# A change to a kernel

A Trainium2 kernel in Tile. Each change is traced through the code before it is run; then its result is given, and at the end why.

## The inputs

From the reference program:

~~~python
D_MODEL = 1024
BATCH = 1
SEQ = 1024
DEPTH = 2
N_HEADS = 16
HEAD_DIM = D_MODEL // N_HEADS
HD = N_HEADS * HEAD_DIM
ROT_DIM = HEAD_DIM // 4
ROPE_THETA = 500000.0
Q_BLOCK = 128
N_KV_GROUPS = 2
HEADS_PER_GROUP = N_HEADS // N_KV_GROUPS
CMP_LEN = 32
CMP_STRIDE = 16
CMP_HIDDEN = 256
SLC_LEN = 64
SLC_TOPK = 16
WIN = 512
D_FF = 2816
CONV_W = 3
N_A_LAYERS = (DEPTH + 1) // 2
N_B_LAYERS = DEPTH // 2
RMS_EPS = 1e-6
NEG = -1e30
FORCED_SCORE = 1e6
FORGET_BIAS = 3.0
kernel_name = "yoco_fox_nsa_convffn"
_drawn_inputs = setup_inputs
def setup_inputs(seed: int = 0) -> dict:
    key = jax.random.key(seed)
    ks = jax.random.split(key, 32)
    f32 = jnp.float32
    nrm = lambda k, shape, s: jax.random.normal(k, shape, f32) * s
    gain = lambda k, shape: 1.0 + 0.02 * jax.random.normal(k, shape, f32)
    D, F, G = D_MODEL, D_FF, N_KV_GROUPS
    return {
        "x": jax.random.normal(ks[0], (BATCH, SEQ, D), f32),
        "positions": jnp.broadcast_to(jnp.arange(SEQ, dtype=jnp.int32), (BATCH, SEQ)),
        "a_norm": gain(ks[1], (N_A_LAYERS, D)),
        "a_w_in": nrm(ks[2], (N_A_LAYERS, D, 3 * HD + N_HEADS), D ** -0.5),
        "a_b_f": FORGET_BIAS + 0.1 * jax.random.normal(ks[3], (N_A_LAYERS, N_HEADS), f32),
        "a_q_gain": gain(ks[4], (N_A_LAYERS, HEAD_DIM)),
        "a_k_gain": gain(ks[5], (N_A_LAYERS, HEAD_DIM)),
        "a_w_out": nrm(ks[6], (N_A_LAYERS, HD, D), HD ** -0.5),
        "kv_norm": gain(ks[7], (D,)),
        "kv_w": nrm(ks[8], (D, 6 * G * HEAD_DIM), D ** -0.5),
        "kc_pe": nrm(ks[9], (CMP_LEN, HEAD_DIM), 0.02),
        "vc_pe": nrm(ks[10], (CMP_LEN, HEAD_DIM), 0.02),
        "kc_w1": nrm(ks[11], (CMP_LEN * HEAD_DIM, CMP_HIDDEN), (CMP_LEN * HEAD_DIM) ** -0.5),
        "kc_w2": nrm(ks[12], (CMP_HIDDEN, HEAD_DIM), CMP_HIDDEN ** -0.5),
        "vc_w1": nrm(ks[13], (CMP_LEN * HEAD_DIM, CMP_HIDDEN), (CMP_LEN * HEAD_DIM) ** -0.5),
        "vc_w2": nrm(ks[14], (CMP_HIDDEN, HEAD_DIM), CMP_HIDDEN ** -0.5),
        "kc_gain": gain(ks[15], (HEAD_DIM,)),
        "ks_gain": gain(ks[16], (HEAD_DIM,)),
        "kw_gain": gain(ks[17], (HEAD_DIM,)),
        "b_norm": gain(ks[18], (N_B_LAYERS, D)),
        "b_w_in": nrm(ks[19], (N_B_LAYERS, D, HD + 3 * N_HEADS), D ** -0.5),
        "b_b_gate": nrm(ks[20], (N_B_LAYERS, 3 * N_HEADS), 0.01),
        "b_q_gain": gain(ks[21], (N_B_LAYERS, HEAD_DIM)),
        "b_w_out": nrm(ks[22], (N_B_LAYERS, HD, D), HD ** -0.5),
        "f_norm": gain(ks[23], (DEPTH, D)),
        "f_w_up": nrm(ks[24], (DEPTH, D, 2 * F), D ** -0.5),
        "f_conv_w": nrm(ks[25], (DEPTH, CONV_W, 2 * F), CONV_W ** -0.5),
        "f_conv_b": nrm(ks[26], (DEPTH, 2 * F), 0.01),
        "f_w_down": nrm(ks[27], (DEPTH, F, D), F ** -0.5),
    }
def setup_inputs(seed=0):
    import zlib
    import numpy as np
    out = dict(_drawn_inputs(seed))
    spreads = {}
    factors = {'a_norm': 4.803,
     'a_q_gain': 8.0,
     'a_k_gain': 8.0,
     'kv_norm': 8.0,
     'kc_pe': 8.0,
     'vc_pe': 58.699,
     'kc_gain': 8.0,
     'ks_gain': 8.0,
     'kw_gain': 8.0,
     'b_norm': 8.0,
     'b_b_gate': 59.015,
     'b_q_gain': 8.0,
     'f_norm': 2.794,
     'f_conv_b': 5.599}
    for name, (base, spread) in spreads.items():
        noise = np.random.default_rng([zlib.crc32(name.encode()), seed]).standard_normal(out[name].shape)
        drawn = base * np.exp(spread * noise) if base else spread * noise
        out[name] = __import__('jax').numpy.asarray(drawn.astype(out[name].dtype))
    for name, factor in factors.items():
        out[name] = (out[name] * factor).astype(out[name].dtype)
    return out
~~~

## The kernel

This version passes the check below. Parts that the changes do not touch are left out, as marked.

~~~python
import math
from contextlib import ExitStack
import concourse.bass as bass
from concourse import mybir
FT = mybir.dt.float32
FR = mybir.dt.float32r
BF = mybir.dt.bfloat16
I32 = mybir.dt.int32
AF = mybir.ActivationFunctionType
OP = mybir.AluOpType
AX = mybir.AxisListType
PSUM = bass.MemoryType.PSUM
DRAM = bass.MemoryType.DRAM
P = 128
T = 1024
D = 1024
NT = T // P
ND = D // P
H = 16
HD = 64
G = 2
F = 2816
# ... lines 23 to 25 left out
NCMP = (T - 32) // 16 + 1
# ... lines 27 to 37 left out
REACH = {"PE": {"DVE": .2, "ACT": .2}, "ACT": {"PE": .27, "DVE": .14, "POOL": .16}, "DVE": {"PE": .26, "ACT": .13, "POOL": .18},
         "POOL": {"PE": .16, "DVE": .13, "ACT": .14}}
DMA = 2.2
PLAN = {
    "fox": dict(F=1e3, R=-1, M=.5, E=-1, N=1, K=-2, H=-.5, L=-1, V=2, G=-5, spread=.5, wo=3),
    "nsa": dict(F=1e3, R=-3, M=-.5, D=-5, K=.5, H=-2, L=.5, V=2, J=-1, G=2, spread=.5, wo=3, cmp=1),
}
class Buf:
# ... lines 46 to 54 stand in the diff
        self.ready, self.waits, self.then = 0.0, 0, []
# ... lines 56 to 63 stand in the diff
        return b
    def add(self, eng, dur, u, kind, fn, after=(), takes=(), uses=()):
        t = Task(eng, dur, u + self.plan.get(kind, 0), fn, takes, (*takes, *uses))
        for b in t.uses:
            b.left += 1
        for a in after:
            a.then.append(t)
            t.waits += 1
        self.tasks.append(t)
        return t
    def chain(self, u, steps, after=(), takes=(), uses=(), ready=0.0):
        for eng, dur, kind, fn in steps:
            t = self.add(eng, dur, u, kind, fn, after, takes, uses)
            t.ready, ready = ready, 0.0
            after, takes, uses = [t], (), (*takes, *uses)
        return t
    def start(self, t, free):
# ... lines 81 to 91 stand in the diff
        ready = {e: [t for t in self.tasks if t.eng == e and not t.waits] for e in free}
        for _ in self.tasks:
            best = None
            for e, l in ready.items():
                c = [(at, t) for t in l for at in [self.start(t, free[e])] if at is not None]
                if c:
                    first = min(at for at, _ in c)
                    at, _, t = min(((at, t.prio, t) for at, t in c if at <= first), key=lambda x: x[1])
                    if best is None or at < best[0]:
                        best = at, t
# ... lines 102 to 109 stand in the diff
            end += DMA if t.eng == "SP" else 0
            for b in t.uses:
                b.left -= 1
                b.free = max(b.free, end)
            for n in t.then:
                n.waits -= 1
                n.ready = max(n.ready, end + (REACH.get(t.eng, {}).get(n.eng, 0) if t.eng != n.eng else 0))
                if not n.waits:
                    ready[n.eng].append(n)
class Sum:
    def __init__(self, room):
        self.room, self.tasks, self.n = room, [], 0
    def rooms(self):
        return dict(uses=[self.room]) if self.tasks else dict(takes=[self.room])
# ... lines 124 to 126 left out
def f32(ap):
    return ap.bitcast(FT)
class Trunk:
    def __init__(self, tc, A):
        self.tc, self.nc, self.A = tc, tc.nc, A
    def pool(self, name, bufs=1, side=None, space=None):
        kw = {"space": space} if space is not None else {}
        if space is not DRAM:
            kw["reuse_waits"] = "tile"
        return self.tc.tile_pool(name=name, bufs=bufs, side=side, **kw)
    def mm3(self, out, a, b, start, stop):
        mm = self.nc.tensor.matmul
        mm(out, a[0], b[0], start=start, stop=False)
        mm(out, a[0], b[1], start=False, stop=False)
        mm(out, a[1], b[0], start=False, stop=stop)
    def split(self, src, hi, lo, lo_eng=None):
        nc = self.nc
        nc.scalar.copy(hi, src)
        (lo_eng or nc.vector).tensor_tensor(lo, src, f32(hi), op=OP.subtract)
    def pcopy(self, out, src):
        self.nc.gpsimd.tensor_scalar(out, src, 1.0, 0.0, op0=OP.mult, op1=OP.add)
# ... lines 148 to 162 left out
        nc, A = self.nc, self.A
# ... lines 164 to 196 left out
        ps = pp.tile([P, 512], FT, name="ps_t", tag="ps_t")
# ... lines 198 to 203 left out
        return [p.tile(shape, FR, name=f"{name}_{x}", tag=f"w{tag}_{x}") for x in "hl"]
    def wraw(self, shape):
        return self.wp.tile(shape, FT, name="w_raw", tag="w_raw")
    def wblock(self, lp, parts, engines=None):
# ... lines 208 to 233 left out
    def xk(self, xT, x, n, k, m=None):
        w = ND // len(xT[x][n])
        return xT[x][n][k // w][:, k % w if m is None else slice(k % w, k % w + m)]
    def xcol(self, xT, x, i, k, m=None):
        return self.xk(xT, x, i // 4, k, m)[..., i % 4 * P:(i % 4 + 1) * P]
    def norm_T(self, sp, ptile, src, i, xT, gain=None, tag="nt_xg", bufs=2, eng=None):
        self.norm_rows(sp.tile([P, D], FT, name="nt_xg", tag=tag, bufs=bufs), sp, src, gain, eng)(ptile, xT, i)
    def norm_rows(self, xg, sp, src, gain=None, eng=None):
        nc = self.nc
        eng = eng or nc.vector
        ss = sp.tile([P, 1], FT, name="nt_ss", bufs=2)
        nc.scalar.activation(xg, src, AF.Square, accum_out=ss)
        r = self.rstd(sp, ss, 1, 1.0 / D)
        if gain is not None:
            if eng is nc.vector:
                eng.scalar_tensor_tensor(xg, src, r, gain, op0=OP.mult, op1=OP.mult)
            else:
                eng.tensor_scalar(xg, src, r, 1.0, op0=OP.mult, op1=OP.mult)
                eng.tensor_tensor(xg, xg, gain, op=OP.mult)
        else:
            eng.tensor_scalar(xg, src, r, 1.0, op0=OP.mult, op1=OP.mult)
        return lambda ptile, xT, i: self.T_split(ptile, xg, xT, i)
# ... lines 256 to 264 left out
    def fox_in(self, xT, qT, kT, vS, extras):
        nc, A = self.nc, self.A
        w_in = A["a_w_in"][0]
        with self.pool("fi_s", 2) as sp, self.pool("fi_w", 3) as wp, \
# ... lines 269 to 275 left out
            ptile = lambda: pp.tile([P, 512], FT, name="ps_t", tag="ps_t")
# ... lines 277 to 290 left out
                    ps = pm.tile([P, 512], FT, name="ps_m")
# ... lines 292 to 326 left out
                ps = pp.tile([P, 4, P], FT, name="ps_t", tag="ps_t")
# ... lines 328 to 351 left out
            order = [0, 2, 1, 3, 4, 5]
# ... lines 353 to 365 left out
                    ps = pm.tile([P, 512], FT, name="ps_m")
# ... lines 367 to 374 left out
            for _ in beside:
                pass
# ... lines 377 to 379 left out
        ss = sp.tile([P, n], FT, name="hn_ss")
        nc.vector.tensor_reduce(ss, o, axis=AX.X, op=OP.add)
        r = self.rstd(sp, ss, n, 1.0 / HD)
        nc.vector.tensor_tensor(o, ps, r[:, :, None].to_broadcast([P, n, HD]), op=OP.mult)
# ... lines 384 to 398 stand in the diff
        sm = {}
        def scores():
            for m in ("nm", "ss", "rs"):
                sm[m] = self.ap_o.tile([P, 2], FT, name=m, bufs=8)
            masks = [m for z, (r, _) in enumerate(rows) for m in product(ps.t, z, r)]
            for out, mask, stop in masks:
                nc.tensor.matmul(out, self.identb, mask, start=False, stop=stop)
        a = F.add("PE", cols / 2400, u, "R", scores, after=load, takes=[ps], uses=uses)
        if joint:
            a = F.add("DVE", .066 + 1.0417e-3 * sum(n for _, n in rows), u, "M", lambda: nc.vector.tensor_reduce(
                sm["nm"], joint(ps.t), axis=AX.X, op=OP.max, negate=True), after=[a], uses=[ps])
        done = []
        for z, (r, n) in enumerate(rows):
            c = slice(z, z + 1)
            b = a if joint else F.add("DVE", .066 + 1.0417e-3 * n, u, "M", lambda z=z, c=c: nc.vector.tensor_reduce(
                sm["nm"][:, c], src(ps.t, z), axis=AX.X, op=OP.max, negate=True), after=[a], uses=[ps])
# ... lines 415 to 423 left out
    def key_tasks(self, u, x, blocks, v, pv, c0, after, uses, then=None, then_after=(), then_uses=()):
        F, nc = self.flow, self.nc
        n = len(blocks) * P
        t, p2 = F.buf("t"), F.buf("p2")
        def turn():
            for r, b in enumerate(blocks):
                nc.tensor.transpose(t.t[:, r * P:(r + 1) * P], b(), self.ident)
        def product():
            first, last = pv.step()
# ... lines 433 to 441 left out
        rooms = pv.rooms()
        rooms["uses"] = [*rooms.get("uses", ()), p2, *then_uses]
        pv.tasks.append(F.add("PE", .006 + n / 1200 + (.44 if then else 0), u + 1 + x, "V", product, after=[l, *then_after, *pv.tasks[:1]], **rooms))
    def join_tasks(self, u, out, pv, heads, n, after, takes, uses):
        nc = self.nc
        half = lambda a: slice(a * HD, (a + 1) * HD)
        def copy():
            for a in heads:
                nc.scalar.copy(out(a)[half(a)], pv(a)[half(1 - a)])
        def add():
            for a in heads:
                nc.vector.tensor_tensor(out(a)[half(a)], pv(a)[half(a)], out(a)[half(a)], op=OP.add)
        return self.flow.chain(u, [("ACT", (.052 + .8333e-3 * n) * len(heads), "J", copy),
                                   ("DVE", (.07 + 1.0417e-3 * n) * len(heads), "J", add)], after, takes, uses)
    def fox_heads(self, p):
        self.hp = p
        self.qbs = [p.tile([66, 512], FR, name=f"qb{n}", bufs=1) for n in range(4)]
# ... lines 459 to 478 stand in the diff
                    p, a = divmod(h, 2)
                    n = 512 * (g + 1)
                    ql = slice(512 * g, n)
                    qk, vb = F.buf("qk"), F.buf("v4")
                    ld = lambda out, src: ("SP", .06, "Q", lambda: nc.sync.dma_start(out(), src))
                    loaded = F.chain(u, [
                        ld(lambda qk=qk: f32(qk.t[0]), qT[p, a, :, ql]),
                        *[ld(lambda x=x, n=n, qk=qk: f32(qk.t[2][x * HD:(x + 1) * HD, :n]), kT[p, a, :HD, :n]) for x in range(2)],
                        ld(lambda qk=qk: f32(qk.t[1][:HD]), qT[p, a, :HD, ql]),
# ... lines 488 to 490 left out
                    def product(ps, z, r, g=g, qk=qk):
                        qa, qb, ka, kb = qk.t
# ... lines 493 to 495 left out
                        for lo in range(0, n, 512):
                            cl = slice(lo, min(n, lo + 512))
# ... lines 498 to 502 left out
                    rows = []
                    width = lambda r: (4 * g + r + 1) * P
                    for rs in [[r] for r in range(4)] if g else [[0, 1], [2, 3]]:
                        rs = [(r, width(r)) for r in rs]
                        rows += self.row_tasks(u, rs, product, sum(2 * n + 140 + (260 if n == P else 0) for _, n in rs),
                                               lambda ps, z, rs=rs: ps[:, 512 * z:512 * z + rs[z][1]],
                                               lambda r, n, pts=pts: pts[r].t[:, :n], pts, [loaded], [qk])
                    pv = Sum(F.buf("v"))
                    nj = 4 * g + 4
                    for j in range(nj):
                        r0 = max(0, j - 4 * g)
# ... lines 514 to 561 stand in the diff
        for k, (load, head, tail) in enumerate(steps):
            raw = F.buf("raw")
            out.append(F.chain(k * F.plan["wo"], [("SP", .06, "Q", lambda f=load, b=raw: f(b.t)), ("ACT", .947, "W", lambda f=head, b=raw: f(b.t)),
                                                  ("POOL", 2.303, "W", lambda f=tail, b=raw: f(b.t))], takes=[raw]))
        return out
    def wout_tiles(self, lp, w):
        nc = self.nc
        tiles = []
        for k in range(8):
            p = self.wp if k < 3 else lp
            tiles.append([p.tile([P, D], FR, name=f"wo_{x}", tag=f"wg_{x}" if k < 3 else f"wo{k}_{x}") for x in "hl"])
        def steps(k):
            h, l = tiles[k]
# ... lines 575 to 641 stand in the diff
        st = {}
        def square():
            if begin:
                begin()
            st["ss"] = self.ap_o.tile([P, 1], FT, name="nt_ss", bufs=2)
            nc.scalar.activation(xg.t, x.t, AF.Square, accum_out=st["ss"])
        def scale():
            nc.vector.scalar_tensor_tensor(xg.t, x.t, self.rstd(self.ap_o, st["ss"], 1, 1.0 / D), g.t, op0=OP.mult, op1=OP.mult)
        load = F.add("SP", .06, u, "Q", lambda: nc.sync.dma_start(x.t, src), after, [x])
        load = F.add("SP", .06, u, "Q", lambda: self.gain_row(g.t, gain), [load], [g])
        d = F.chain(u, [("ACT", 1.09, "Q", square), ("DVE", 2.5, "Q", scale)], [load], [xg], [x, g])
        for c in (0, 4):
            ps = F.buf("t")
            def turn(c=c, ps=ps):
                for k in range(4):
                    nc.tensor.transpose(ps.t[:, k * P:(k + 1) * P], xg.t[:, (c + k) * P:(c + k + 1) * P], self.ident)
            t = F.add("PE", .44, u, "F", turn, after=[d], takes=[ps], uses=[xg])
            src4 = lambda ps=ps: ps.t.rearrange("p (k t) -> p k t", t=P)
            hi, lo = (lambda x=x, c=c: self.xcol(xT, x, i, c, 4) for x in range(2))
# ... lines 661 to 667 stand in the diff
        CH = 2
        with self.pool("ff_w", 3) as wp, self.pool("ff_a", 3) as ap, self.pool("ff_pu", 3, space=PSUM) as pu, \
                self.pool("ff_pd", 2, space=PSUM) as pd:
            def up(f):
                accs = []
                ws = []
                for s in range(2):
                    w = self.wraw([P, ND, P])
# ... lines 676 to 678 left out
                    self.split(w, wh, wl, nc.gpsimd)
                    ws.append((wh, wl, pu.tile([P, T], FT, name="ps_u", tag="ps_u")))
                w = wp.tile([P, D], FT, name="wd_raw", tag="wd_raw", bufs=1)
                nc.sync.dma_start(w, w_dn[f * P:(f + 1) * P, :])
                end = f == NF - 1
                down_weights = self.wtile(0, None, [P, D], "wd") if end else [wp.tile([P, D], FR, name=f"wd_{x}", bufs=3) for x in "hl"]
                self.split(w, *down_weights, nc.gpsimd)
                order = [(s, n) for s in range(2) for n in range(2)]
# ... lines 687 to 693 stand in the diff
                        self.mm3(ps[:, cl], (wh[:, k], wl[:, k]), [self.xk(xT, x, n, k) for x in range(2)], k == 0, k == ND - 1)
                    if s not in seen:
                        seen.add(s)
                        continue
                    c = s * NF + f
                    acc = ap.tile([P, T], FT, name="acc", tag="acc", bufs=4)
                    nc.scalar.activation(acc, ps, AF.Identity, bias=cb[:, c:c + 1], scale=cw[2][:, c:c + 1])
                    for j, sh in ((1, 1), (0, 2)):
                        nc.vector.scalar_tensor_tensor(acc[:, sh:], ps[:, :T - sh], cw[j][:, c:c + 1], acc[:, sh:],
# ... lines 703 to 707 left out
                gh, gl = (ap.tile([P, T], FR, name=f"g{x}", tag="acc" if end else f"g{x}", bufs=4 if end else 3) for x in "hl")
                self.split(ga, gh, gl)
                return (gh, gl), down_weights
            def down(ch, last):
                for i in range(NT):
                    tl = slice(i * P, (i + 1) * P)
                    for c in range(2):
                        cl = slice(c * 512, (c + 1) * 512)
                        ps = pd.tile([P, 512], FT, name="ps_d", tag="ps_d")
                        for n, (g, w) in enumerate(ch):
                            self.mm3(ps, (g[0][:, tl], g[1][:, tl]), (w[0][:, cl], w[1][:, cl]), n == 0, n == len(ch) - 1)
                        nc.vector.tensor_tensor(h[i][:, cl], ps, h[i][:, cl], op=OP.add)
                    if last and out is not None:
# ... lines 721 to 728 stand in the diff
                cur = []
                for n, f in enumerate(fs):
                    cur.append(up(f))
                    if pend and n == (len(fs) - 1 if m == len(chunks) - 1 else 0):
# ... lines 733 to 735 left out
    def rope_tables(self, cp, tp, pp):
        nc, A = self.nc, self.A
# ... lines 738 to 742 left out
        ps = pp.tile([P, 512], FT, name="ps_t", tag="ps_t")
# ... lines 744 to 755 left out
        shape = [P, NT + 1, 8]
        ang = tp.tile(shape, FT, name="ang")
        nc.vector.tensor_tensor(ang, p9[:, :, None].to_broadcast(shape), inv[:, None, :].to_broadcast(shape), op=OP.mult)
        self.turns = []
        yield
        for name, turn, shift in (("sin", 0.0, 0.0), ("cos", 0.25, math.pi / 2)):
# ... lines 762 to 781 left out
    def rotate(self, sp, x, i, n, p=P, turn=None):
# ... lines 783 to 804 left out
        nc, A = self.nc, self.A
# ... lines 806 to 821 left out
                ps = pm.tile([P, 512], FT, name="ps_m")
# ... lines 823 to 826 left out
                ps = pt.tile([P, 512], FT, name="ps_t", tag="ps_t")
# ... lines 828 to 857 left out
                raw = sp.tile([P, 256], FT, name="raw", tag="raw", bufs=2)
# ... lines 859 to 861 left out
                def turn(i, raw):
                    pr = pt.tile([P, 2, P], FT, name="ps_t", tag="ps_t")
                    for c in range(2):
                        nc.tensor.transpose(pr[:, c], raw[:, c * P:(c + 1) * P], self.ident)
                    for c, n in enumerate(("kc", "vc")):
                        for g in range(G):
                            rows = slice(g * HD, (g + 1) * HD)
                            t0 = g * T + i * P
                            nc.scalar.copy(R[n][:HD, t0:t0 + P], pr[rows, c])
                            e = 1 if t0 == 0 else 0
                            nc.vector.tensor_copy(R[n][HD:, t0 + e - 1:t0 + P - 1], pr[rows, c, e:])
# ... lines 873 to 895 left out
                def turn():
                    for k in range(4):
                        nc.tensor.transpose(ps()[:, k * P:(k + 1) * P], q[:, k * P:(k + 1) * P], self.ident)
# ... lines 899 to 902 left out
                return [("PE", .44, "F", turn), ("ACT", .478, "Q", lambda: nc.scalar.activation(hi(), ps(), AF.Copy, scale=gq)),
                        ("DVE", .602, "Q", lambda: nc.vector.scalar_tensor_tensor(lo(), ps(), gq, f32(hi()), op0=OP.mult, op1=OP.subtract)),
                        ("SP", .24, "Q", store)]
            def spill_here(q, i, b):
                ps = pt.tile([P, 512], FT, name="ps_t", tag="ps_t")
                hi, lo = (sp.tile([P, 512], FR, name=f"sp_{x}", bufs=1) for x in "hl")
# ... lines 909 to 939 left out
    def compress_steps(self, kv, sp, wp, cc, pt, pc, pe, R, gain):
        nc, A = self.nc, self.A
# ... lines 942 to 944 left out
        for c in ("kc", "vc"):
# ... lines 946 to 983 left out
                pr = pt.tile([P, 2, P], FT, name="ps_t", tag="ps_t")
# ... lines 985 to 995 left out
            def second(c=c):
# ... lines 997 to 1005 left out
                else:
                    for g in range(G):
                        src = po[g * HD:g * HD + NCMP, :HD]
                        for a in range(2):
                            v = kv["vc"][g][a]
                            self.pcopy(v, self.zero.to_broadcast([P, P]))
                            rows = slice(a * HD, a * HD + NCMP)
# ... lines 1013 to 1017 left out
            ps = pt.tile([P, 512], FT, name="ps_t", tag="ps_t")
# ... lines 1019 to 1026 left out
        def chain(*fs):
            return lambda: [f() for f in fs]
# ... lines 1029 to 1033 left out
    def nsa_attn(self, kv, q_dram, spills, wo, steps, res, dst, norms):
        nc = self.nc
        with ExitStack() as es:
            self.attn_flow(es, "nsa", dict(pt0=(6, [P, T], FT, False), pt1=(5, [P, 640], FT, False), p2=(4, [P, 512], FR, True),
                                           q=(3, [P, 4, P], FR, False), c=(1, [P, 4, P], FR, True), ot=(2, [P, 2, P], FT, False),
                                           o=(2, [P, 8, P], FR, True)))
            F, plan = self.flow, self.flow.plan
            gate = kv["gate"]
            self.raw_ring()
# ... lines 1043 to 1049 stand in the diff
                j0 = max(0, i - 4) if br else 0
                kh, kl = kv["k"][br][qb.g]
                edge = br and i >= 4
                def product(ps, z, r):
                    hq = qb.t[:, r, :]
                    off = 512 - (4 - j0) * P if (i + 1 - j0) * P > 512 and br else 512 * z
                    masks = []
                    for lo in (j0 // 4 * 512, 512):
# ... lines 1058 to 1061 left out
                        cl = slice(c0 % 512, c0 % 512 + c1 - c0)
                        first, last = edge and c0 == j0 * P, c1 == (i + 1) * P
# ... lines 1064 to 1098 left out
                a = F.add("DVE", .6, u, "M", lambda: nc.vector.tensor_tensor(e(), sc(), sm["m"][:, :, None].to_broadcast(wide), op=OP.subtract),
                          after=[a], takes=[eb], uses=[ps])
                none = [("DVE", .6, "D", lambda: nc.vector.scalar_tensor_tensor(e(), mask_c[:, None, :].to_broadcast(wide), 0.0, e(),
                                                                               op0=OP.is_equal, op1=OP.mult))] if i == 0 else []
# ... lines 1103 to 1105 left out
                def turn():
                    for r in range(4):
                        nc.tensor.transpose(t.t[:, r * P:(r + 1) * P], eb.t[:, r * P:(r + 1) * P], self.ident)
# ... lines 1109 to 1111 left out
                                       ("DVE", .602, "L", lambda: nc.vector.tensor_tensor(hl(1), t.t, f32(hl(0)), op=OP.subtract))],
# ... lines 1113 to 1147 left out
            for i in range(NT - 1, -1, -1):
                o = F.buf("o")
                done = []
                for g in range(G):
                    qs, loaded = [], []
                    for b in range(2):
# ... lines 1154 to 1156 left out
                        loaded.append(F.add("SP", .06, u, "Q", lambda qb=qb, src=src: nc.sync.dma_start(f32(qb.t), src),
                                            after=[spilled[k] for k in spilled if k == (i, g)], takes=[qb]))
# ... lines 1159 to 1162 left out
                    for b in range(2):
                        pv = Sum(F.buf("v"))
# ... lines 1165 to 1170 left out
                if i == 4:
                    uses = [t for t in F.tasks if t.eng == "PE"]
# ... lines 1173 to 1175 left out
    def kv_tiles(self, p, U):
# ... lines 1177 to 1181 left out
        kv["spare"] = U(2, [2 * T], "R_vc", FT)
        kv["kc"] = [p.tile([P, P], FR, name=f"kc{x}") for x in "hl"]
        kv["vc"] = [[p.tile([P, P], FR, name=f"vc{g}{a}") for a in range(2)] for g in range(G)]
        kv["gate"] = p.tile([P, NT, 3 * H], FT, name="gate")
        return kv
    def build(self, out):
        A, nc = self.A, self.nc
        with self.pool("const", 1) as cp, self.pool("dram", 1, space=DRAM) as dp, self.pool("w", 3) as self.wp:
# ... lines 1190 to 1196 stand in the diff
            def extras(sp, pp):
                yield from self.rope_tables(cp, sp, pp)
                todo = [(A["f_conv_w"][l, j], 2 * NF, f"cw{l}{j}") for l in range(2) for j in range(3)]
                todo += [(A["f_conv_b"][l], 2 * NF, f"cb{l}") for l in range(2)]
                todo += [(A["kv_norm"], ND, "g_kv"), (A["b_norm"][0], ND, "g_b")]
                todo += [(A[f"{c}_pe"].rearrange("l d -> (l d)"), 16, f"pe_{c}") for c in ("kc", "vc")]
                cols = {}
# ... lines 1204 to 1207 left out
                self.kv_cols = cols["g_kv"], cols["g_b"], {c: cols[f"pe_{c}"] for c in ("kc", "vc")}
            heads, x_pool, u_pool, wo_pool = (ExitStack() for _ in range(4))
            nc.scalar.preload_act_table_set("natural_log_exp_and_others")
            self.consts(cp, cp, None)
            self.zeros(cp)
            self.fox_heads(heads.enter_context(self.pool("heads", 3, side="right")))
            xp = x_pool.enter_context(self.pool("xt_i", 1, side="right"))
            self.fox_in(self.xtiles(xp), qT, kT, vS, extras)
# ... lines 1216 to 1229 stand in the diff
                if i == 0:
                    self.rope_sin()
                nc.sync.dma_start(h_dram[1][i], h[i])
                if i:
# ... lines 1234 to 1240 stand in the diff
                x_pool.close()
                wo, steps = self.wout_tiles(wo_pool.enter_context(self.pool("wo_b", 1, side="right")), A["b_w_out"][0])
                xT = [[None, None] for x in range(2)]
                def later_half():
                    xT[0][1] = [U(0, [ND, 512], "xT_u0")]
                    xT[1][1] = [U(n, [ND // 2, 512], f"xT_u{n}") for n in (1, 2)]
                def norm_args(i):
                    return h_dram[2][i], A["f_norm"][1], xT, later_half if i == NT - 1 else None
                self.nsa_attn(kv, q_dram, spills, wo, steps, lambda i: h_dram[1][i], lambda i: h_dram[2][i], norm_args)
            wo_pool.close()
            with self.pool("h_b", 1) as hp:
                xp = x_pool.enter_context(self.pool("xt_b", 1, side="right"))
# ... lines 1253 to 1259 stand in the diff
       "vc_pe", "kc_w1", "kc_w2", "vc_w1", "vc_w2", "kc_gain", "ks_gain", "kw_gain", "b_norm", "b_w_in", "b_b_gate",
       "b_q_gain", "b_w_out", "f_norm", "f_w_up", "f_conv_w", "f_conv_b", "f_w_down"]
def kernel(**inputs):
    import numpy as np
# ... lines 1264 to 1267 left out
    arrays, args = {}, {}
    for name in INS:
        a = np.ascontiguousarray(inputs[name])
        arrays[f"in_{name}"] = a
        args[name] = nc.dram_tensor(f"in_{name}", a.shape, mybir.dt.from_np(a.dtype), kind="ExternalInput").ap()
# ... lines 1273 to 1277 left out
~~~

## The check

Each version is built for the chip and then run in the instruction-level simulator with its race detector on. The run must end, and the outputs must be finite and agree with the reference within bounds. A version can fail by a data race, a semaphore race, a deadlock, NaN or inf, wrong values, a read of memory that it has not written, or a refusal by the build. The simulator fills memory that was never written with NaN and refuses most reads of bytes that still belong to an earlier tile. Tile gives a tile its slot at its first write; tiles of one tag take their slots in the order in which the code first writes them, while other ready work may be reordered; a deadlock over slots is found when the kernel is built.

## Change 1, to the kernel above

~~~diff
--- before.py
+++ after.py
@@ -46,9 +46,21 @@
     def __init__(self, ring):
         self.ring, self.left, self.free, self.t = ring, 0, 0.0, None
 class Ring:
-    def __init__(self, size, make, ordered):
-        self.size, self.make, self.ordered = size, make, ordered
-        self.made, self.taken = [], []
+    def __init__(self, make, size=0, ordered=True):
+        self.turn = size > 0
+        self.make = [make] * size if size else make
+        self.rooms, self.ordered = [None] * len(self.make), ordered
+        self.made, self.n = [], 0
+    def room(self):
+        rooms = [self.n % len(self.rooms)] if self.turn else range(len(self.rooms))
+        c = [(b.free + .2 if b else 0.0, k) for k in rooms for b in [self.rooms[k]] if b is None or not b.left]
+        return min(c) if c else (None, None)
+    def take(self, b, make=True):
+        k = self.room()[1]
+        self.rooms[k] = b
+        self.n += 1
+        if make:
+            b.t = self.make[k]()
 class Task:
     def __init__(self, eng, dur, prio, fn, takes, uses):
         self.eng, self.dur, self.prio, self.fn, self.takes, self.uses = eng, dur, prio, fn, takes, uses
@@ -56,8 +68,8 @@
 class Flow:
     def __init__(self, plan):
         self.plan, self.rings, self.tasks = plan, {}, []
-    def ring(self, name, size, make, ordered=True):
-        self.rings[name] = Ring(size, make, ordered)
+    def ring(self, name, *args, **kw):
+        self.rings[name] = Ring(*args, **kw)
     def buf(self, name):
         b = Buf(self.rings[name])
         b.ring.made.append(b)
@@ -81,11 +93,12 @@
         at = max(free, t.ready)
         for b in t.takes:
             r = b.ring
-            k = len(r.taken) - r.size
-            if r.ordered and r.made[len(r.taken)] is not b or k >= 0 and r.taken[k].left:
+            if r.ordered and r.made[r.n] is not b:
                 return None
-            if k >= 0:
-                at = max(at, r.taken[k].free + .2)
+            first, _ = r.room()
+            if first is None:
+                return None
+            at = max(at, first)
         return at
     def run(self):
         free = {t.eng: 0.0 for t in self.tasks}
@@ -102,8 +115,7 @@
             at, t = best
             ready[t.eng].remove(t)
             for b in t.takes:
-                b.ring.taken.append(b)
-                b.t = b.ring.make()
+                b.ring.take(b)
             t.fn()
             end = at + t.dur
             free[t.eng] = end
@@ -384,15 +396,17 @@
     def attn_flow(self, es, tag, rooms):
         en = es.enter_context
         self.ap_o = en(self.pool("at_sm", 2))
-        ps_s, ps_t, ps_v = (en(self.pool(f"at_p{x}", n, space=PSUM)) for x, n in (("s", 2), ("t", 3), ("v", 1)))
         self.flow = Flow(PLAN[tag])
-        self.flow.ring("s", 2, lambda: ps_s.tile([P, T], FT, name="ps_s", tag="ps_s"))
-        self.flow.ring("t", 3, lambda: ps_t.tile([P, 512], FT, name="ps_t", tag="ps_t"), False)
-        self.flow.ring("v", 1, lambda: ps_v.tile([P, 512], FT, name="pv"))
-        for name, (n, shape, dt, pair) in rooms.items():
-            p = en(self.pool(f"at_{name}", n))
-            self.flow.ring(name, n, lambda p=p, name=name, shape=shape, dt=dt, pair=pair:
-                           [p.tile(shape, dt, name=f"{name}_{x}") for x in "hl"] if pair else p.tile(shape, dt, name=name))
+        def ring(name, n, shape, dt, pair=False, space=None, **kw):
+            def room(k):
+                p = en(self.pool(f"at_{name}{k}", 1, space=space))
+                return lambda: [p.tile(shape, dt, name=f"{name}_{x}") for x in "hl"] if pair else p.tile(shape, dt, name=name)
+            self.flow.ring(name, [room(k) for k in range(n)], **kw)
+        ring("s", 2, [P, T], FT, space=PSUM)
+        ring("t", 3, [P, 512], FT, space=PSUM, ordered=False)
+        ring("v", 1, [P, 512], FT, space=PSUM)
+        for name, room in rooms.items():
+            ring(name, *room)
     def row_tasks(self, u, rows, product, cols, src, dst, pts, load, uses, gate=None, joint=None):
         F, nc = self.flow, self.nc
         ps = F.buf("s")
@@ -459,20 +473,21 @@
         for t in self.qbs:
             self.pcopy(t[HD:66, :], self.one[HD:66, :].to_broadcast([2, 512]))
         self.loaded = 0
-    def fox_attn(self, qT, kT, vS, o_dram, wo_steps, early):
+    def fox_attn(self, qT, kT, vS, o_late, wo_steps, early):
         nc, hp = self.nc, self.hp
         sp = lambda out, src: lambda: nc.sync.dma_start(out(), src)
         with ExitStack() as es:
             rooms = {f"pt{r}": (2, [P, (5 + r) * P], FT, False) for r in range(4)}
-            rooms.update(p2=(6, [P, 512], FR, True), oo=(2, [P, 512], FT, False),
-                         oi=(1, [P, 8, P], FT, False), ohl=(1, [P, 8, P], FR, True))
+            rooms.update(p2=(5, [P, 512], FR, True), ohl=(1, [P, 8, P], FR, True))
             self.attn_flow(es, "fox", rooms)
             F = self.flow
-            F.ring("v4", 4, lambda: hp.tile([P, NT, P], FR, name="v", bufs=4))
-            F.ring("qk", 3, lambda: [hp.tile([P, 512], FR, name="qa"), self.next_qb(), hp.tile([P, T], FR, name="ka"), hp.tile([66, T], FR, name="kb")])
+            F.ring("v4", lambda: hp.tile([P, NT, P], FR, name="v", bufs=4), 4)
+            F.ring("qk", lambda: [hp.tile([P, 512], FR, name="qa"), self.next_qb(), hp.tile([P, T], FR, name="ka"),
+                                  hp.tile([66, T], FR, name="kb")], 3)
             self.raw_ring()
             wo = self.wo_tasks(wo_steps)
-            oo, written = {}, {g: [] for g in range(2)}
+            outs = [es.enter_context(self.pool("o_early", 1)).tile([P, 8, 512], FT, name="o_early"), o_late]
+            written = [[], []]
             u = 0
             for g in range(2):
                 for h in range(H):
@@ -514,48 +529,47 @@
                         self.key_tasks(u, (j + .5) / nj * F.plan["spread"],
                                        [lambda r=r, j=j, pts=pts: pts[r].t[:, j * P:(j + 1) * P] for r in range(r0, 4)],
                                        lambda j=j, vb=vb: vb.t[:, j, :], pv, r0 * P, [*rows[r0:], loaded_v], [*pts[r0:], vb])
-                    if a == 0:
-                        oo = F.buf("oo")
-                    done = self.join_tasks(u + 1, lambda _, oo=oo: oo.t, lambda _, pv=pv: pv.room.t, [a], 512,
-                                           pv.tasks if a == 0 else [*pv.tasks, first],
-                                           [oo] if a == 0 else [], [pv.room] if a == 0 else [pv.room, oo])
-                    if a == 1:
-                        ql = slice(512 * g, 512 * (g + 1))
-                        written[g].append(F.add("SP", .06, u + 1, "Q", lambda p=p, ql=ql, oo=oo: nc.sync.dma_start(o_dram[p, :, ql], oo.t),
-                                                after=[done, first], uses=[oo]))
-                    first = done
+                    written[g].append(self.join_tasks(u + 1, lambda _, out=outs[g][:, p]: out, lambda _, pv=pv: pv.room.t, [a], 512,
+                                                      pv.tasks, [], [pv.room]))
                     u += 1
-                for i, tiles, res, dst in (early[:-1], early[-1:])[g]:
-                    o, hl = F.buf("oi"), F.buf("ohl")
-                    cols = o_dram[:, :, i * P:(i + 1) * P].rearrange("a p t -> p a t")
-                    d = F.chain(1e3 + u, [
-                        ("SP", .06, "Q", lambda o=o, cols=cols: nc.sync.dma_start(o.t, cols)),
-                        ("ACT", .947, "Q", lambda o=o, hl=hl: nc.scalar.copy(hl.t[0], o.t)),
-                        ("DVE", 1.135, "Q", lambda o=o, hl=hl: nc.vector.tensor_tensor(hl.t[1], o.t, f32(hl.t[0]), op=OP.subtract))],
-                        [*written[0], *rows] if g else written[0], [o, hl])
-                    self.proj_tasks(u, tiles, hl, res, dst, [d, *wo])
+                for i, tiles, res, dst in (early[:4], early[4:])[g]:
+                    hl = F.buf("ohl")
+                    parts = [(slice(0, 8), written[0])] if g == 0 else [(slice(0, 7), written[1][:14]), (slice(7, 8), written[1][14:])]
+                    ready = []
+                    for n, (ks, done) in enumerate(parts):
+                        src = outs[g][:, ks, i % 4 * P:(i % 4 + 1) * P]
+                        steps = [("ACT", .09 + .107 * (ks.stop - ks.start), "Q", lambda hl=hl, ks=ks, src=src: nc.scalar.copy(hl.t[0][:, ks], src)),
+                                 ("DVE", .07 + .133 * (ks.stop - ks.start), "Q", lambda hl=hl, ks=ks, src=src: nc.vector.tensor_tensor(
+                                     hl.t[1][:, ks], src, f32(hl.t[0][:, ks]), op=OP.subtract))]
+                        ready.append(F.chain(1e3 + u, steps, done, *(([], [hl]) if n else ([hl],))))
+                    self.proj_tasks(u, tiles, hl, res, dst, [*wo, ready[0]], ready[1:])
             F.run()
     def next_qb(self):
         self.loaded += 1
         return self.qbs[self.loaded % 4]
     def raw_ring(self):
-        self.flow.ring("raw", 3, lambda: self.wraw([P, D]))
-    def proj_tasks(self, u, wo, o, res, dst, after):
+        self.flow.ring("raw", lambda: self.wraw([P, D]), 3)
+    def proj_tasks(self, u, wo, o, res, dst, after, late=()):
         F, nc = self.flow, self.nc
         x = F.buf("raw")
         load = F.add("SP", .06, u, "Q", lambda: nc.sync.dma_start(x.t, res), after=after[:1], takes=[x])
-        after = [*after, load]
+        sums = []
         for c in range(2):
             cl = slice(c * 512, (c + 1) * 512)
             ps = F.buf("t")
             def product(k, cl=cl, ps=ps):
                 self.mm3(ps.t, [t[:, k] for t in o.t], [t[:, cl] for t in wo[k]], k == 0, k == 7)
             for k in range(8):
-                t = F.add("PE", .645, u, "G" if k else "F", lambda k=k, f=product: f(k), after=after, takes=[] if k else [ps], uses=[o, ps] if k else [o])
+                t = F.add("PE", .645, u, "G" if k else "F", lambda k=k, f=product: f(k), after=[*after, *late] if late and k == 7 else after,
+                          takes=[] if k else [ps], uses=[o, ps] if k else [o])
                 after = [t]
-            after = [F.add("DVE", .602, u, "Q", lambda cl=cl, ps=ps: nc.vector.tensor_tensor(x.t[:, cl], ps.t, x.t[:, cl], op=OP.add),
-                           after=after, uses=[ps, x])]
-        return F.add("SP", .06, u, "Q", lambda: nc.sync.dma_start(dst, x.t), after=after, uses=[x])
+                if late and k == 6:
+                    next_half = t
+            sums.append(F.add("DVE", .602, u, "Q", lambda cl=cl, ps=ps: nc.vector.tensor_tensor(x.t[:, cl], ps.t, x.t[:, cl], op=OP.add),
+                              after=[t, load], uses=[ps, x]))
+            if late:
+                after = [next_half]
+        return F.add("SP", .06, u, "Q", lambda: nc.sync.dma_start(dst, x.t), after=sums, uses=[x])
     def wo_tasks(self, steps):
         F = self.flow
         out = []
@@ -575,67 +589,53 @@
             return (lambda t: nc.sync.dma_start(t, w[k * P:(k + 1) * P, :]), lambda t: nc.scalar.copy(h, t),
                     lambda t: nc.gpsimd.tensor_tensor(l, t, f32(h), op=OP.subtract))
         return tiles, [steps(k) for k in range(8)]
-    def out_tile(self, wo, src, pm, sink, size=2, mtag="ps_t"):
-        oh, ol = src()
-        yield
-        for c in range(2):
-            cl = slice(c * 512, (c + 1) * 512)
-            ps = pm.tile([P, 512], FT, name="ps_m", tag=mtag)
-            for k in range(8):
-                self.mm3(ps, (oh[:, k], ol[:, k]), (wo[k][0][:, cl], wo[k][1][:, cl]), k == 0, k == 7)
-                if k == 7:
-                    sink(ps, cl)
-                if k % size == size - 1:
-                    yield
-    def from_dram(self, o_dram, i, sp):
-        def src():
-            p = sp()
-            o = p.tile([P, 8, P], FT, name="o_in", tag="nt_xg")
-            self.nc.sync.dma_start(o, o_dram[:, :, i * P:(i + 1) * P].rearrange("a p t -> p a t"))
-            oh, ol = (p.tile([P, 8, P], FR, name=f"o{x}") for x in "hl")
-            self.split(o, oh, ol)
-            return oh, ol
-        return src
     def gain_row(self, t, ap):
         self.nc.sync.dma_start(t, ap[None, :].to_broadcast([P, D]))
         return t
-    def out_rest(self, wo, o_dram, res, h_dram, done, h, gain, xT):
+    def out_rest(self, wo, o_late, res, h_dram, done, h, gain, xT):
         nc = self.nc
         with self.pool("op_s", 2) as sp, self.pool("op_pt", 3, space=PSUM) as pp, self.pool("op_pm", 4, space=PSUM) as pm:
             gain = self.gain_row(sp.tile([P, D], FT, name="gain_f", bufs=1), gain)
-            norms = list(range(NT - 2))
+            norms = list(range(NT // 2))
             def norm():
                 i = norms.pop(0)
-                if i < done:
-                    nc.sync.dma_start(h[i], h_dram[i])
+                nc.sync.dma_start(h[i], h_dram[i])
                 self.norm_T(sp, lambda: pp.tile([P, 512], FT, name="ps_t", tag="ps_t"), h[i], i, xT, gain,
                             eng=nc.vector)
             def tile(i):
                 nc.sync.dma_start(h[i], res(i))
-                def sink(ps, cl):
+                o = [sp.tile([P, 8, P], FR, name=f"o{x}") for x in "hl"]
+                self.split(o_late[:, :, i % 4 * P:(i % 4 + 1) * P], *o)
+                yield
+                for c in range(2):
+                    cl = slice(c * 512, (c + 1) * 512)
+                    ps = pm.tile([P, 512], FT, name="ps_m")
+                    for k in range(8):
+                        self.mm3(ps, [t[:, k] for t in o], [t[:, cl] for t in wo[k]], k == 0, k == 7)
                     nc.vector.tensor_tensor(h[i][:, cl], ps, h[i][:, cl], op=OP.add)
-                return self.out_tile(wo, self.from_dram(o_dram, i, lambda: sp), pm, sink, 8, "ps_m")
+                yield
             gens = [tile(i) for i in range(done, NT)]
+            next(gens[0])
             for n, g in enumerate(gens):
-                if n == 0:
-                    next(g)
                 if n + 1 < len(gens):
                     next(gens[n + 1])
-                if norms[0] < done + n:
-                    norm()
-                for _ in g:
-                    pass
+                norm()
+                next(g)
             while norms:
                 norm()
+            for i in range(NT // 2, done):
+                nc.sync.dma_start(h[i], h_dram[i])
     def last_norms(self, h, src, rows, gain, xT, ap, wp, pd):
         gain = self.gain_row(wp.tile([P, D], FT, name="gain_l", tag="wd_raw", bufs=1), gain)
+        turns = []
         for i in rows:
             if src is not None:
                 self.nc.sync.dma_start(h[i], src[i])
-            self.norm_T(ap, lambda: pd.tile([P, 512], FT, name="ps_d", tag="ps_d"), h[i], i, xT, gain, "acc", 4,
-                        self.nc.vector)
+            turn = self.norm_rows(ap.tile([P, D], FT, name="nt_xg", tag="acc", bufs=4), ap, h[i], gain)
+            turns.append(lambda i=i, turn=turn: turn(lambda: pd.tile([P, 512], FT, name="ps_d", tag="ps_d"), xT, i))
         for i in range(4, NT) if src is not None else ():
             self.nc.sync.dma_start(h[i], src[i])
+        return turns
     def norm_tasks(self, u, src, gain, xT, begin, i, after):
         F, nc = self.flow, self.nc
         x, g, xg = (F.buf("raw") for _ in range(3))
@@ -661,7 +661,7 @@
             F.chain(u, [("ACT", .478, "Q", lambda a=src4, hi=hi: nc.scalar.copy(hi(), a())),
                         ("DVE", .602, "Q", lambda a=src4, hi=hi, lo=lo: nc.vector.tensor_tensor(lo(), a(), f32(hi()), op=OP.subtract))],
                     [t], uses=[ps])
-    def ffn(self, layer, xT, h, conv, out=None, head=None, tail=None):
+    def ffn(self, layer, xT, h, conv, head, out=None, tail=None):
         nc, A = self.nc, self.A
         w_up, w_dn = A["f_w_up"][layer], A["f_w_down"][layer]
         cw, cb = conv
@@ -687,7 +687,9 @@
                 if f == 0:
                     order = [(s, n) for n in ((1, 0) if layer else (0, 1)) for s in range(2)]
                 seen = set()
-                for s, n in order:
+                for m, (s, n) in enumerate(order):
+                    while f == 0 and m == 2 and turns:
+                        turns.pop(0)()
                     wh, wl, ps = ws[s]
                     cl = slice(n * 512, (n + 1) * 512)
                     for k in range(ND):
@@ -721,8 +723,7 @@
                         nc.sync.dma_start(out[i * P:(i + 1) * P, :], h[i])
                     if last and tail is not None:
                         tail(i, ap, pu)
-            if head is not None:
-                head(ap, wp, pd)
+            turns = head(ap, wp, pd)
             chunks = [list(range(a, min(a + CH, NF))) for a in range(0, NF, CH)]
             pend = None
             for m, fs in enumerate(chunks):
@@ -1043,7 +1044,7 @@
             spilled = {}
             for i, b, f in spills:
                 raw = F.buf("raw")
-                raw.ring.taken.append(raw)
+                raw.ring.take(raw, False)
                 spilled[i, b] = f(F, raw)
             ready = self.wo_tasks(steps)
             def scores(i, br, qb):
@@ -1190,7 +1191,6 @@
             qT = dp.tile([8, 2, 2 * HD, T], FT, name="s_q")
             kT = dp.tile([8, 2, 2 * HD + 2, T], FT, name="s_k")
             vS = dp.tile([T, H, P], FT, name="s_v")
-            o_dram = dp.tile([8, P, T], FT, name="s_o")
             q_dram = dp.tile([NT, G, 2, HD, 8, P], FT, name="s_qb")
             h_dram = [dp.tile([NT, P, D], FT, name=f"s_h{n}") for n in range(3)]
             conv = []
@@ -1216,14 +1216,15 @@
             x_pool.close()
             res = lambda i: A["x"][0, i * P:(i + 1) * P, :]
             wo, steps = self.wout_tiles(wo_pool.enter_context(self.pool("wo_a", 1)), A["a_w_out"][0])
-            early = [(i, wo, res(i), h_dram[0][i]) for i in range(4)]
-            self.fox_attn(qT, kT, vS, o_dram, steps, early)
+            o_late = wo_pool.enter_context(self.pool("o_late", 1)).tile([P, 8, 512], FT, name="o_late")
+            early = [(i, wo, res(i), h_dram[0][i]) for i in range(5)]
+            self.fox_attn(qT, kT, vS, o_late, steps, early)
             heads.close()
             u = u_pool.enter_context(self.pool("u", 1, side="right"))
             U = lambda n, shape, name, dt=FR: u.tile([P, *shape], dt, name=name, tag=f"U{n}")
             h = [t[:, i] for n, w in ((0, 4), (1, 2), (2, 2)) for t in [U(n, [w, D], f"h{n}", FT)] for i in range(w)]
             xT = self.xtiles(x_pool.enter_context(self.pool("xt_a", 1, side="right")))
-            self.out_rest(wo, o_dram, res, h_dram[0], 4, h, A["f_norm"][0], xT)
+            self.out_rest(wo, o_late, res, h_dram[0], 5, h, A["f_norm"][0], xT)
             wo_pool.close()
             def tail(i, sp, pp):
                 ptile = lambda: pp.tile([P, T], FT, name="ps_u", tag="ps_u")
@@ -1234,7 +1235,7 @@
                     self.norm_T(sp, ptile, h[i - 1], i - 1, xT, None, "acc", 4, nc.gpsimd)
                 if i == NT - 1:
                     self.norm_T(sp, ptile, h[i], i, xT, None, "acc", 4, nc.gpsimd)
-            self.ffn(0, xT, h, conv[0], None, lambda *p: self.last_norms(h, None, (6, 7), A["f_norm"][0], xT, *p), tail)
+            self.ffn(0, xT, h, conv[0], lambda *p: self.last_norms(h, None, (4, 5, 6, 7), A["f_norm"][0], xT, *p), None, tail)
             with self.pool("kv", 1) as kp:
                 kv = self.kv_tiles(kp, U)
                 spills = self.nsa_in(None, xT, kv, q_dram)
@@ -1253,7 +1254,7 @@
                 for x in range(2):
                     xT[x][0] = [xp.tile([P, ND, 512], FR, name=f"xT{x}0")]
                 h = [hp.tile([P, D], FT, name=f"h{i}") for i in range(NT)]
-                self.ffn(1, xT, h, conv[1], out[0], lambda *p: self.last_norms(h, h_dram[2], (3, 2, 1, 0), A["f_norm"][1], xT, *p))
+                self.ffn(1, xT, h, conv[1], lambda *p: self.last_norms(h, h_dram[2], (3, 2, 1, 0), A["f_norm"][1], xT, *p), out[0])
             x_pool.close()
             u_pool.close()
 INS = ["x", "positions", "a_norm", "a_w_in", "a_b_f", "a_q_gain", "a_k_gain", "a_w_out", "kv_norm", "kv_w", "kc_pe",
~~~

### Trace

1. Hunks in order.
 - `Ring`: per-room slots, `room()`, `take()`; `turn` mode when a `size` is given. `Flow.ring` forwards arguments; `start` and `run` use them.
 - `attn_flow`: each room of `s`, `t`, `v`, `pt*`, `p2` and the rest becomes its own one-buffer pool.
 - `fox_attn`: `oo`, `oi` and `o_dram` go; `p2` drops from 6 to 5; `o_early` and `o_late` `[P, 8, 512]` arrive; joins write them directly; `ohl` is filled in one or two parts.
 - `proj_tasks`: `late` argument, residual load unchained from the matmuls.
 - `out_tile` and `from_dram` removed; `out_rest` reads `o_late`; norms cover 0..3.
 - `last_norms` returns transposes that `up(0)` runs at `m == 2`.
 - `nsa_attn`: `raw.ring.take(raw, False)`.
 - `build`: five early tiles, new signatures.

2. Ring trips. For `s`, `rooms=[None, None]`. The first two takes give rooms 0 and 1. A third needs a room with `not b.left`, meaning every task using that buffer has already been emitted. Only then does `self.make[k]()` ask the same one-slot pool for a tile, so the old tile's accessors precede the new first write in code order. No slot cycle results. In `turn` mode only room `n % size` is offered. `made[r.n]` cannot run past the end, because an untaken buffer is still in the list.

3. Can `take(raw, False)` fail? Room 0 is `None`, so spill 0 lands there; `f(F, raw)` then adds uses. Spills 1 and 2 would land in rooms 1 and 2. A fourth would get `(None, None)` and index a list with None. The length of `spills` is built in left-out lines. The `w_raw` tag has three slots, which is all that spills held live together could occupy, so three or fewer is the consistent reading. Left slightly open.

4. PSUM. Fox and NSA: `s` 2 × 2 banks, `t` 3, `v` 1 make 8. `out_rest`: 3 + 4 = 7. FFN: 3 × 2 + 2 = 8. Fits.

5. SBUF in fox, KiB per partition: heads 8 + 16 + 6 + 12 + 12 = 54; `pt*` 26; `p2` 20; `ohl` 8; `o_early` 16; `o_late` 16; `wo_a` 40; `wg` 24; `w_raw` 12. Sum 216, against 196 before. `out_rest`: 40 + 16 + 32 (`U`) + 64 (`xt_a`) + 36 + 28 = 216 too. The Trainium skill's SBUF page gives 224 active and about 208 after descriptor scratch. Is 208 the limit here? The unchanged NSA phase settles it: flow 24 + 12.5 + 16 + 6 + 4 + 2 + 16 = 80.5, `wo_b` 40, `w` 36, `U` 32, `kc`/`vc`/`gate` 4.5, total 193. Keys for two branches and two groups as hi/lo f32r need at least 16 even perfectly packed, and values at least 8. The part of them that later blocks still read cannot sit in `U`, which `later_half` refills by then. So a passing phase likely needs about 217 plus constants. The usable limit therefore likely exceeds 208, and the new 216 peaks likely do not exceed that phase. The constructor that sets the scratch is left out, so some doubt stays.

6. Joins. Head `h`: `p, a = divmod(h, 2)`, target `outs[g][:, p]`, rows `half(a)`. h=0 writes rows 0..63 of p=0; h=1 rows 64..127; h=15 rows 64..127 of p=7. The ACT copy and then the DVE add are chained. The halves are disjoint, so dropping the old `first` ordering loses nothing. The lambda binds `out` by default and receives `a` as `_`. Every element of both tiles is written over 16 heads.

7. `ohl` for g=0: i=0..3 read columns `i % 4 * P` after all 16 `written[0]`. For g=1, i=4 reads columns 0..127 of `o_late` (tokens 512..639): part 0 covers pairs 0..6 after 14 joins, part 1 covers pair 7 after the last two. The order is right for the data.

8. Part 1 only *uses* `hl`; part 0 takes it. Can part 1 run while `hl.t` is None? No edge joins them. Part 0 is ready after head 13 and once the i=3 projection has released the single `ohl` room. Part 1 is ready after heads 14 and 15, which are two heads of roughly 8 to 10 µs later by the listed durations. Both ACT tasks have equal priority, and `min` returns the earlier list entry. The four early projections (about 41 µs of PE) start at `F` priority in PE gaps, then run at `G` = -5 ahead of the g=1 heads. Across sixteen wide heads (around 150 µs) eight gaps are probable. If they failed to appear, the build would stop on a None subscript. This is an estimated ordering, not a forced one, and remains the weak spot.

9. `proj_tasks`. With `late`, c=0 k=7 waits for part 1 while c=1 k=0 follows c=0 k=6. The two groups use different `t` rooms, hence different banks, so the interleaved `start` flags clear separate zero regions, as the Trainium skill's PSUM page requires. Each add waits on its own k=7 task `t` and on `load`. The final store waits on both `sums`. Without `late`, `after` is the k=7 task, so c=1 follows c=0.

10. Does the earlier load block `raw`? `after[:1]` is now `wo[0]`; the ring is ordered, so the eight `wo` raws come first, then residuals. Three residuals may be held; the fourth waits for the first store, whose projection needs only `ohl`, `wo` and `t`. In NSA a projection can hold two `t` rooms before its residual arrives, leaving the third for norms and turns. A second projection taking that third room as well would need to overtake a whole query block. No cycle in the likely schedule.

11. `out_rest`: generators for 5, 6, 7. `next(gens[0])` loads and splits; n=0 splits 6, norms 0, multiplies 5; n=1 splits 7 into the slot freed by 5, norms 1; n=2 norms 2; then norm 3. The trailing `yield` prevents StopIteration. `h[0..3]` and then `h[4]` are loaded from `h_dram[0]`, written by the early stores, through tracked DRAM tiles. `o_late` lives in `wo_pool`, closed only afterwards.

12. FFN head. Four `nt_xg` tiles fill the four `acc` slots. `up(0)` first runs two order entries that need no `acc`: for layer 0 `(0,0),(1,0)` read token half 0, written by norms 0..3; for layer 1 n=1 reads the half NSA wrote. At `m == 2` all turns are emitted, filling the other half, and only afterwards does `(0, n)` reach `ap.tile(... tag="acc")`. So the slots are released in code order before the fifth `acc`. The gain tile shares `wd_raw` with one buffer, but its reads are emitted in `norm_rows`, before `wd_raw` is rewritten. `turns` is bound before `up` is first called, and the lambdas bind `i` and `turn`.

13. Call signatures: `ffn(0, ..., head, None, tail)` and `ffn(1, ..., head, out[0])` match the new order. No printed line still names `o_dram`, `oo` or `out_tile`.

14. Weighing. Reads, banks and slots close. Open points are the model-dependent take of `hl` in step 8, then the space limit and the spill count. The riskiest new access is part 1's write to `hl.t[0][:, 7:8]`; the estimate that `([hl],)` in part 0 is taken two heads earlier supports it. The forecast is a pass.

Verdict before the run: it passes the check (chance of passing: 84 in 100).

### Result

The version passed the check.

## Why change 1 passed

A near version read memory that it had not written, or went out of bounds:

~~~text
RuntimeError: Attempt to read data for sbuf tensor h1_7246 (id: 1442) accessed memory that's potentially conflicting with
  - v_6223 (line 484, 
~~~

From that version to this one:

~~~diff
--- before.py
+++ after.py
@@ -600,6 +600,5 @@
             def norm():
                 i = norms.pop(0)
-                if i < done:
-                    nc.sync.dma_start(h[i], h_dram[i])
+                nc.sync.dma_start(h[i], h_dram[i])
                 self.norm_T(sp, lambda: pp.tile([P, 512], FT, name="ps_t", tag="ps_t"), h[i], i, xT, gain,
                             eng=nc.vector)
@@ -625,4 +624,6 @@
             while norms:
                 norm()
+            for i in range(NT // 2, done):
+                nc.sync.dma_start(h[i], h_dram[i])
     def last_norms(self, h, src, rows, gain, xT, ap, wp, pd):
         gain = self.gain_row(wp.tile([P, D], FT, name="gain_l", tag="wd_raw", bufs=1), gain)
~~~

The easiest break was `h[4]`. The rule comes from the code and the message: every row of `h` needs a write before the FFN reads it, since its bytes lie in a new tile.

`early` now covers five tiles, so row 4 is projected in `fox_attn` and stored only to `h_dram[0][4]`. `out_rest` runs `tile(i)` for 5, 6 and 7, and `norms = list(range(NT // 2))` loads rows 0 to 3. Row 4 is in neither. `for i in range(NT // 2, done): nc.sync.dma_start(h[i], h_dram[i])` runs once, for i = 4. Then `last_norms(h, None, (4, 5, 6, 7), ...)` reads `h[4]` with `src` None, so nothing there loads it.

The near version lacked that loop. Its message names a read of `h1` conflicting with `v`. In `for n, w in ((0, 4), (1, 2), (2, 2))`, `h1` holds rows 4 and 5; row 5 is written by `tile(5)`, so row 4 is the unwritten half, still owned by a `v` tile of the closed `heads` pool. The message does not name the reading instruction; the `Square` activation on `h[4]` in `norm_rows` is the likely one.

The other edit, dropping `if i < done`, changes nothing: i is at most 3 and `done` is 5.

On a chip. No chip run of this version is shown, and a pass in the simulator leaves that open.

The trace in hindsight. Step 11 decided it: it follows rows 0 to 3, then "`h[4]`", to their loads from `h_dram[0]`. Step 14 ranked part 1's write to `hl` as riskier, whereas the near version broke at `h[4]`.



The pass settles three doubts for this build: part 0 took `hl` before part 1 ran (step 8), the 216 KiB peaks fit (step 5), and `spills` did not overrun the three raw rooms (step 3). Step 8 rested on estimated durations, step 5 on unseen key and value tiles and scratch size, step 3 on the left-out building of `spills`; step 10's "likely schedule" was also a judgement. Step 11's row-by-row count needed none of these.

To carry over. When a change moves the boundary between rows finished early through DRAM and rows finished in place, list for each row the line that writes its SBUF tile before the next phase reads it, especially rows between the old and new boundary.
